# A change to a kernel

A Trainium2 kernel in raw Bass. Each change is traced through the code before it is run; then its result is given, and at the end why.

## The inputs

From the reference program:

~~~python
D_MODEL = 1024
BATCH = 1
SEQ = 512
DEPTH = 1
DEC_BATCH = 8
DEC_SEQ = 1
PAST_LEN = 2048
PAGE_SIZE = 128
ATT_HEADS = 8
ATT_HEAD_DIM = 64
ATT_WIDTH = ATT_HEADS * ATT_HEAD_DIM
MOBA_BLOCK = 256
MOBA_TOPK = 3
ATT_QUERY_CHUNK = 64
M_HEADS = 4
M_WIDTH = D_MODEL
M_V_DIM = M_WIDTH // M_HEADS
M_QK_DIM = M_V_DIM // 2
M_QK_WIDTH = M_HEADS * M_QK_DIM
M_CONV = 4
M_CHUNK = 64
NORM_EPS = 1e-6
NEG_SCORE = -1e30
COLUMN_WIDTHS = (ATT_WIDTH, ATT_WIDTH, ATT_WIDTH, ATT_WIDTH, 2 * M_QK_WIDTH, M_WIDTH, M_WIDTH, M_WIDTH,
                 2 * M_HEADS, D_MODEL, D_MODEL)
kernel_name = "moba_mlstm_gated_parallel_decoder_step"
F32 = jnp.float32
_drawn_inputs = setup_inputs
def setup_inputs(seed: int = 0) -> dict:
    key = jax.random.key(seed)
    ks = jax.random.split(key, 24)
    n_pages = PAST_LEN // PAGE_SIZE
    n_phys = (DEC_BATCH * n_pages * 5) // 4
    d_in = sum(COLUMN_WIDTHS)
    def nrm(k, shape, s=1.0):
        return s * jax.random.normal(k, shape, F32)
    page_table = jax.random.permutation(ks[0], n_phys)[:DEC_BATCH * n_pages]
    page_table = page_table.reshape(DEC_BATCH, n_pages).astype(jnp.int32)
    b_if = jnp.concatenate([nrm(ks[1], (DEPTH, M_HEADS), 0.1),
                            jnp.linspace(3.0, 6.0, M_HEADS, dtype=F32)[None] + nrm(ks[2], (DEPTH, M_HEADS), 0.1)],
                           axis=-1)
    return {
        "x_prompt": nrm(ks[3], (BATCH, SEQ, D_MODEL)),
        "x_sample": nrm(ks[4], (DEC_BATCH, DEC_SEQ, D_MODEL)),
        "cache_k": nrm(ks[5], (DEPTH, n_phys, PAGE_SIZE, ATT_HEADS, ATT_HEAD_DIM)),
        "cache_v": nrm(ks[6], (DEPTH, n_phys, PAGE_SIZE, ATT_HEADS, ATT_HEAD_DIM)),
        "state_C": nrm(ks[7], (DEPTH, DEC_BATCH, M_HEADS, M_V_DIM, M_QK_DIM)),
        "state_n": nrm(ks[8], (DEPTH, DEC_BATCH, M_HEADS, M_QK_DIM)),
        "state_m": nrm(ks[9], (DEPTH, DEC_BATCH, M_HEADS), 0.5),
        "state_conv": nrm(ks[10], (DEPTH, DEC_BATCH, M_CONV - 1, 2 * M_QK_WIDTH)),
        "page_table": page_table,
        "c_prompt": nrm(ks[11], (BATCH, D_MODEL)),
        "c_sample": nrm(ks[12], (DEC_BATCH, D_MODEL)),
        "w_ada": nrm(ks[13], (DEPTH, D_MODEL, 3 * D_MODEL), 0.5 * D_MODEL ** -0.5),
        "b_ada": nrm(ks[14], (DEPTH, 3 * D_MODEL), 0.02),
        "norm_g": 1.0 + nrm(ks[15], (DEPTH, D_MODEL), 0.05),
        "w_in": nrm(ks[16], (DEPTH, D_MODEL, d_in), D_MODEL ** -0.5),
        "b_if": b_if,
        "w_conv": nrm(ks[17], (DEPTH, M_CONV, 2 * M_QK_WIDTH), M_CONV ** -0.5),
        "b_conv": nrm(ks[18], (DEPTH, 2 * M_QK_WIDTH), 0.02),
        "m_norm_g": 1.0 + nrm(ks[19], (DEPTH, M_WIDTH), 0.05),
        "w_att": nrm(ks[20], (DEPTH, ATT_WIDTH, D_MODEL), ATT_WIDTH ** -0.5),
        "w_mlstm": nrm(ks[21], (DEPTH, M_WIDTH, D_MODEL), M_WIDTH ** -0.5),
        "w_out": nrm(ks[22], (DEPTH, D_MODEL, D_MODEL), D_MODEL ** -0.5),
        "final_g": 1.0 + nrm(ks[23], (D_MODEL,), 0.05),
    }
def setup_inputs(seed=0):
    import zlib
    import numpy as np
    out = dict(_drawn_inputs(seed))
    spreads = {}
    factors = {'cache_k': 8.0, 'cache_v': 8.0, 'm_norm_g': 8.0}
    for name, (base, spread) in spreads.items():
        noise = np.random.default_rng([zlib.crc32(name.encode()), seed]).standard_normal(out[name].shape)
        drawn = base * np.exp(spread * noise) if base else spread * noise
        out[name] = __import__('jax').numpy.asarray(drawn.astype(out[name].dtype))
    for name, factor in factors.items():
        out[name] = (out[name] * factor).astype(out[name].dtype)
    return out
~~~

## The kernel

This version passes the check below. Parts that the changes do not touch are left out, as marked.

~~~python
from contextlib import ExitStack
import concourse.bass as bass
from concourse import mybir
ALU = mybir.AluOpType
ACT = mybir.ActivationFunctionType
F32 = mybir.dt.float32
F32R = mybir.dt.float32r
I32 = mybir.dt.int32
AX = mybir.AxisListType.X
P = 128
D = 1024
KT = D // P
T = 512
TT = T // P
B = 8
NT = T + B
HALF = NT // 2
AH, DH = 8, 64
AW = AH * DH
# ... lines 20 to 25 stand in the diff
EPS = 1e-6
NEG = -1e30
SCALE = DH ** -0.5
KSCALE = MQ ** -0.5
# ... lines 30 to 42 left out
class Chain:
    def __init__(self, eng, sem):
        self.eng, self.sem, self.base, self.k = eng, sem, 0, 0
    def __call__(self, ins):
        ins.then_inc(self.sem, 1)
        self.k += 1
        self.eng.wait_ge(self.sem, self.base + self.k)
    def loop(self, i, per):
        self.start = self.base + self.k
        self.base, self.k, self.per = self.start + i * per, 0, per
    def end(self, trips):
        assert self.k == self.per, (self.k, self.per)
        self.base, self.k = self.start + trips * self.per, 0
def decoder_step(nc, I, O):
# ... lines 57 to 69 left out
    with ExitStack() as ctx:
        names = set()
        def sb(name, shape, dt=F32):
            return ctx.enter_context(nc.sbuf_tensor("sb_" + name, shape, dt))
        def sem(name):
            assert name not in names
            names.add(name)
            return ctx.enter_context(nc.semaphore(name))
        ps = ctx.enter_context(nc.psum_tensor("ps", [P, 8, 512], F32))
# ... lines 79 to 82 left out
        ident = sb("ident", [P, P])
# ... lines 84 to 90 stand in the diff
        groupsum = sb("groupsum", [P, 9])
# ... lines 92 to 102 left out
        with nc.sbuf_tensor("sb_gated", [P, 6240], F32) as gated:
# ... lines 104 to 108 left out
        modp = gated[:, 0:1024].rearrange("p (s n) -> p s n", s=2)
# ... lines 110 to 113 left out
        with nc.sbuf_tensor("sb_arenaA", [P, 10240], F32) as arenaA:
# ... lines 115 to 118 left out
        vpairs = (arenaA[:, 0:4096].rearrange("p (g n) -> p n g", n=AW),
                  arenaA[:, 4096:8704].rearrange("p (g n) -> p n g", n=AW))
        vhalf = arenaA[:, 8192:8704]
# ... lines 122 to 137 stand in the diff
            ap = arenaB[:, used[0]:used[0] + n]
            used[0] += n
            assert used[0] <= 11904, used
            return ap.rearrange(shape, **kw) if shape else ap
        vrow = work(P)[0:V_ROWS, :]
        xt = work(TT * D, "p (s n) -> p s n", s=TT)
# ... lines 144 to 160 left out
        v1 = work(TT * 257, "p (j n) -> p j n", j=TT)
        go = work(2 * NT, "p (u n) -> p u n", u=2)
        gz = work(2 * NT, "p (u n) -> p u n", u=2)
        wtF = work(4 * 640)
        sqh = cacc[:, :, :].rearrange("p e n -> p (e n)").rearrange("p (q n) -> p q n", q=TT)
        wt = wtF.rearrange("p (j n) -> p j n", n=640)
# ... lines 167 to 173 stand in the diff
        cS = work(2 * D, "p (s n) -> p s n", s=2)
        cW = (work(D), score)
        used[0] = 0
        oT = work(2 * NT, "p (s n) -> p s n", s=2)
        oS = work(2 * B, "p (s n) -> p s n", s=2)
# ... lines 179 to 186 left out
        xs2 = work(D)[0:B, :]
# ... lines 188 to 194 stand in the diff
        ss = sb("ss", [P, 5])
        rstd = sb("rstd", [P, 5])
        G = sb("G", [P, 5, 2 * MH])
        gf = sb("gf", [P, 5, MH])
        lf = sb("lf", [P, 5, MH])
        bc = sb("bc", [P, TT, MH])
        ec = sb("ec", [P, TT, MH])
        Mc = sb("Mc", [P, TT, MH])
# ... lines 203 to 211 stand in the diff
        mx = ps[:, 6, T - TT:T]
# ... lines 213 to 230 left out
        cvS = sb("cvS", [P, KT, B])
        cvP = sb("cvP", [P, KT, B])
        vS = sb("vS", [P, KT, B])
        goS = sb("goS", [P, KT, B])
        gzS = sb("gzS", [P, KT, B])
# ... lines 236 to 244 stand in the diff
        rbc = sb("rbc", [P, B, MH])
# ... lines 246 to 249 left out
        ld_c, ld_vec, ld_small, ld_x = (sem(n) for n in ("ld_c", "ld_vec", "ld_small", "ld_x"))
        ld_st, ld_n, ld_xo = (sem(n) for n in ("ld_st", "ld_n", "ld_xo"))
        ld_ada = [sem(f"ld_ada{i}") for i in range(2)]
        ld_w = [sem(f"ld_w{i}") for i in range(4)]
        ld_page = [sem(f"ld_page{i}") for i in range(KV_SLOTS)]
        ld_C = [sem(f"ld_C{i}") for i in range(2)]
        hi_done = sem("hi_done")
        lo_done = sem("lo_done")
        z_half = sem("z_half")
        z_done = sem("z_done")
        z_free = sem("z_free")
        page_free = [sem(f"page_free{i}") for i in range(KV_SLOTS)]
        pair_free = [sem(f"pair_free{i}") for i in range(2)]
        pool_mult = sem("pool_mult")
        consts, ss_set, c_silu, c_T, v_col = (
            sem(n) for n in ("consts", "ss_set", "c_silu", "c_T", "v_col"))
        ada_used, ada_ev, t_mod, mod_rdy, x_sq, x_var, x_std, x_nrm = (
            sem(n) for n in ("ada_used", "ada_ev", "t_mod", "mod_rdy", "x_sq", "x_var", "x_std", "x_nrm"))
        t_x, xT_act, xT_dve = (sem(n) for n in ("t_x", "xT_act", "xT_dve"))
        h_dve, h_hi, h_lo, qp_ev, q_mm, q_ev, if_hi, if_lo = (
            sem(n) for n in ("h_dve", "h_hi", "h_lo", "qp_ev", "q_mm", "q_ev", "if_hi", "if_lo"))
        gt_mm, gt_ev, g_mm, g_dve, g_act, g_pe, st_ev = (
            sem(n) for n in ("gt_mm", "gt_ev", "g_mm", "g_dve", "g_act", "g_pe", "st_ev"))
        selc_rdy, qbc_mm, qbc_rdy, qk_done, smx, sexp, rinv_rdy, pnorm, pt_mm, pt_ev, pt4_ev = (
            sem(n) for n in ("selc_rdy", "qbc_mm", "qbc_rdy", "qk_done", "smx", "sexp", "rinv_rdy", "pnorm", "pt_mm", "pt_ev",
                           "pt4_ev"))
        kn_mm, kn_ev, vn_mm, vn_ev, pv_done, ya_done = (
            sem(n) for n in ("kn_mm", "kn_ev", "vn_mm", "vn_ev", "pv_done", "ya_done"))
        sel_pe, sel_dve, sel_act, mx_read = sem("sel_pe"), sem("sel_dve"), sem("sel_act"), sem("mx_read")
        vsum_rdy, ys_mm, ys_ev, selm_rdy, mb_mm, w_exp, w_rdy, wsc_rdy = (
            sem(n) for n in ("vsum_rdy", "ys_mm", "ys_ev", "selm_rdy", "mb_mm", "w_exp", "w_rdy", "wsc_rdy"))
        cv_rdy, sg_rdy, st_mm, vt_mm, vt_ev, mpt_rdy, kt_mm, kw_rdy = (
            sem(n) for n in ("cv_rdy", "sg_rdy", "st_mm", "vt_mm", "vt_ev", "mpt_rdy", "kt_mm", "kw_rdy"))
# ... lines 283 to 288 stand in the diff
            sem(n) for n in ("fin_pe", "fin_dve", "fin_act", "ya_rdy", "ya_hi", "ym_hi", "ya_lo", "ym_lo"))
        uu_rdy, u_hi, u_lo, ot_act, ot_rdy, ot_mm, y_acc, y_sq, y_var, y_std, y_rdy, y_gain, y_act, q_lo, kq_lo = (
            sem(n) for n in ("uu_rdy", "u_hi", "u_lo", "ot_act", "ot_rdy", "ot_mm", "y_acc", "y_sq", "y_var", "y_std", "y_rdy", "y_gain", "y_act",
                               "q_lo", "kq_lo"))
        st_k, st_v, st_misc, st_pre, st_c, st_y = (
            sem(n) for n in ("st_k", "st_v", "st_misc", "st_pre", "st_c", "st_y"))
        st_C = [sem(f"st_C{i}") for i in range(2)]
        dve_chain, act_chain, pool_chain = sem("dve_chain"), sem("act_chain"), sem("pool_chain")
# ... lines 297 to 300 left out
        def _(sp):
# ... lines 302 to 319 left out
            sp.dma_start(cN[0:B, :], I["c_sample"]).then_inc(ld_c, 16)
            sp.dma_start(cN[B:B + 1, :], I["c_prompt"]).then_inc(ld_c, 16)
# ... lines 322 to 334 left out
            sp.dma_start(bif[:, :], I["b_if"][0:1].broadcast_to([P, 2 * MH])).then_inc(ld_small, 16)
            sp.dma_start(wif[:, :, :], w_in[:, :, CIF:CIF + 2 * MH]).then_inc(ld_small, 16)
            sp.dma_start(m0[:, :], I["state_m"][0]).then_inc(ld_small, 16)
            sp.dma_start(stC, I["state_conv"][0].rearrange("b j d -> (b j) d")).then_inc(ld_st, 16)
# ... lines 339 to 365 left out
            with sp.Fori(0, PAIRS - 1) as t:
# ... lines 367 to 373 stand in the diff
                    tile(j, n + j, ml_tile(j + 4, h) if j < 4 else following(j - 4, hh))
# ... lines 375 to 432 left out
        def _(pe):
            mm = nc.tensor.matmul
            tr = nc.tensor.transpose
# ... lines 436 to 548 left out
            def ptrans(e):
                for k, b, c in ((0, 4, 0), (1, 5, 0), (3, 5, 384), (2, 6, 0)):
                    for q in range(k, TT):
                        last = tr(ps[:, b, c + (q - k) * P:c + (q - k + 1) * P], prA[:, e, q, k * P:(k + 1) * P],
                                  ident[:, :])
                last.then_inc(pt_mm, 1)
            def pv(e):
                for k in range(TT):
                    last = mm(ps[DH * e:DH * e + DH, 7, k * P:T], vN[:, k, DH * e:DH * e + DH], pT[:, k, k * P:T],
                              start=(k == 0), stop=(k == TT - 1))
# ... lines 559 to 566 stand in the diff
                    ztile(0, n, hH, hL)
# ... lines 568 to 572 left out
                    ztile(1, n + 1, hH, hL)
# ... lines 574 to 580 stand in the diff
                        tok = slice(j * P, min((j + 1) * P, NT))
                        last = mm(ps[0:tok.stop - tok.start, 5, 8 * j:8 * j + 8], gT[:, tok], pairsum[:, :],
# ... lines 583 to 585 left out
                    pe.wait_ge(q_lo, 1)
# ... lines 587 to 590 left out
                else:
                    pe.wait_ge(g_dve, 3)
# ... lines 593 to 600 left out
                ztile(2, n + 2, hH, hL, parts=(0, 1) if before else (0,))
# ... lines 602 to 613 stand in the diff
                pe.wait_ge(ya_done, t + 1)
                for j in range(TT):
                    last = tr(ps[:, 7, j * P:(j + 1) * P], kT[:, j * P:(j + 1) * P], ident[:, :])
# ... lines 617 to 632 left out
                attention(t + 1, True)
# ... lines 634 to 640 stand in the diff
                    ztile(0, n, hH, hL)
# ... lines 642 to 654 left out
                if first:
                    pe.wait_ge(sel_dve, 4)
                    tr(ps[0:B * AH, 7, 0:P], mxA[:, :], ident[:, :]).then_inc(sel_pe, 1)
                    pe.wait_ge(sel_dve, 5)
                    mm(ps[:, 7, 128:192], ones[0:B * AH, :], dg64[:, :], start=True, stop=True).then_inc(sel_pe, 1)
# ... lines 660 to 672 left out
                if first:
                    pe.wait_ge(vt_ev, 2)
                    pe.wait_ge(sel_dve, 7)
                    mm(ps[:, 7, 256:320], ones[:, :], mxA[:, :], start=True, stop=True).then_inc(sel_pe, 1)
# ... lines 677 to 737 left out
            mm(ps[:, 7, :], ones[0:B, :], pend.rearrange("p b n -> p (b n)"), start=True, stop=True).then_inc(sel_pe, 1)
# ... lines 739 to 748 left out
            pe.wait_ge(sam_dve, 1)
            mm(ps[:, 7, 0:64], ones[0:B, :], dgS[:, :, :].rearrange("p b n -> p (b n)"), start=True, stop=True)\
                .then_inc(sam_pe, 1)
            for k in range(KT):
                last = tr(ps[0:11, 4 + k // 4, (k % 4) * P:(k % 4 + 1) * P], preS[:, k, :], ident[:, :])
            last.then_inc(sam_pe, 1)
# ... lines 755 to 761 stand in the diff
                at = (8 * (MH - 1) + s) * 32
                for g in range(STEP_PAGES):
                    last = mm(ps[32 * g:32 * g + 32, 6, :], score[:, at:at + 32], page[:, s % 4, g * AW:(g + 1) * AW],
# ... lines 765 to 775 left out
            pe.wait_ge(sam_act, 3)
            pe.wait_ge(kq_lo, 1)
            def key_query(e, t):
                pe.wait_ge(selg_rdy, 2 * t + e + 1)
                pe.wait_ge(kq_used, 2 * t + e + 1)
# ... lines 781 to 790 stand in the diff
                for e in range(2):
# ... lines 792 to 794 left out
            pe.wait_ge(sam_dve, 3)
            pe.wait_ge(kq_used, 2 + 6)
            mm(ps[:, 7, 64:96], ones[0:B, :], dgS[:, :, 0:MH], start=True, stop=True).then_inc(sam_pe, 1)
            pe.wait_ge(ya_lo, 1)
            for j in range(8):
                if j == 1:
                    pe.wait_ge(sam_dve, 4)
# ... lines 802 to 820 left out
            def out_turn(s, j):
# ... lines 822 to 825 left out
                tr(ps[0:B, 5 + 2 * s, 0:P], oT[:, s, T:NT], ident[:, :]).then_inc(ot_mm, 1)
# ... lines 827 to 854 left out
        def _(act):
            chain = Chain(act, act_chain)
            f = nc.scalar.activation
            def high(j, n, quad, ks=KT, after_short=False):
                act.wait_ge(ld_w[j % 4], 16 * (quad + 1))
                for half, used in ((0, z_done if after_short else z_half), (1, z_done)):
                    part = slice(half * ks // 2, (half + 1) * ks // 2)
# ... lines 862 to 872 left out
            def chunk(buf, i):
                return buf[:, bass.ds(i, 1), :].rearrange("p o n -> p (o n)")
# ... lines 875 to 911 left out
            def prompt_high(half):
                act.wait_ge(h_dve, 3 * half + 1)
                part = slice(4 * half, 4 * half + 4)
                f(hH[:, part, T:NT], hS[:, part, 0:B], ACT.Copy).then_inc(h_hi, 1)
# ... lines 916 to 938 left out
            def gate_rows():
                act.wait_ge(gt_mm, 1)
                f(halves(gT[:, 0:T]), ps[0:4 * MH, 4:6, 0:T // 2], ACT.Copy)
# ... lines 942 to 949 stand in the diff
                f(gf[:, :, :], gf[:, :, :], ACT.Ln, bias=1.0).then_inc(g_act, 1)
            def gate_exps():
                act.wait_ge(g_dve, 6)
                f(em[:, :, :], mt[:, :, :], ACT.Exp, scale=-1.0).then_inc(g_act, 1)
                act.wait_ge(g_dve, 7)
                f(aw[:, :, :], aw[:, :, :], ACT.Exp)
                f(gs[:, 2, :], gs[:, 1, :], ACT.Exp, scale=-1.0).then_inc(g_act, 1)
# ... lines 957 to 966 left out
            def normalise(e, t):
                act.wait_ge(rinv_rdy, 2 * t + e + 1)
                for q in range(TT):
                    last = f(prA[:, e, q, 0:(q + 1) * P], prA[:, e, q, 0:(q + 1) * P], ACT.Copy,
                             scale=rinv[:, e, q:q + 1])
# ... lines 972 to 979 left out
            def copy_out(e, t, before):
# ... lines 981 to 983 left out
                act.wait_ge(qbc_mm, 2 * t + e + 1)
# ... lines 985 to 1053 left out
            act.dma_start(O["k_s"].rearrange("o b q h d -> (o b q) (h d)"), ksN[:, 0, :]).then_inc(st_misc, 16)
            act.dma_start(O["v_s"].rearrange("o b q h d -> (o b q) (h d)"), ksN[:, 1, :]).then_inc(st_misc, 16)
            leave(1, T_ML + 3, mvT[:, 1, :], ACT.Copy, chunk(vS, 1))
            act.wait_ge(ya_done, 1 + PAIRS)
# ... lines 1058 to 1064 stand in the diff
                if e == 0:
                    ada_leave(5, 6, 4).then_inc(ada_ev, 1)
            high(2, T_ML + 6, T_ML // 4 + 1)
            leave(0, T_ML + 4, go[:, 0, :], ACT.Sigmoid, chunk(goS, 0))
# ... lines 1069 to 1071 left out
            def choice_weights():
                act.wait_ge(sel_dve, 6)
                f(score, score, ACT.Exp, scale=SCALE)
                f(selfp[:, :, :], selfp[:, :, :], ACT.Exp, scale=SCALE).then_inc(sel_act, 1)
            def sums_leave(h, bank, col):
                return f(yaS[:, :, bass.ds(2 * h - 2, 2)].rearrange("p c e -> p e c"),
                         ps[:, bank, col:col + 2 * PAIRS].rearrange("p (e c) -> p e c", e=2), ACT.Copy)
            def decays(h, first):
                act.wait_ge(mb_mm, h + 1)
# ... lines 1081 to 1087 stand in the diff
                if first:
                    choice_weights()
            def mlstm(h, first):
                n, quad = T_ML + 8 * h, T_ML // 4 + 2 * h
                if first:
                    decays(h, True)
                else:
# ... lines 1095 to 1103 left out
                    for e in range(2):
                        act.wait_ge(cv_rdy, 2 * h + e + 1)
                        f(qkc[:, e, :], ps[:, 4 + e, :], ACT.Silu).then_inc(sg_rdy, 1)
# ... lines 1107 to 1155 left out
            act.dma_start(O["conv_s"][0, :, 0:2, :], I["state_conv"][0, :, 1:3, :]).then_inc(st_misc, 16)
# ... lines 1157 to 1163 stand in the diff
            gate_leave(0, 0)
# ... lines 1165 to 1167 left out
            f(preN.rearrange("p (a n) -> p a n", a=2), ps[0:11, 4:6, :], ACT.Copy).then_inc(sam_act, 1)
            act.wait_ge(sam_act, 2)
            act.dma_start(O["conv_p"][0, 0], preN[0:3, :]).then_inc(st_pre, 16)
# ... lines 1171 to 1178 stand in the diff
            act.wait_ge(sam_pe, 4)
            f(kqr[:, 0:2 * AW], kqN[:, :], ACT.Copy).then_inc(sam_act, 1)
# ... lines 1181 to 1184 left out
            act.wait_ge(sam_dve, 3)
            act.dma_start(O["n_s"][0], nN).then_inc(st_misc, 16)
# ... lines 1187 to 1290 left out
        def _(pool):
            chain = Chain(pool, pool_chain)
            tt = nc.gpsimd.tensor_tensor
            def fill(ap, value, pattern, mult, op, other, base=0):
                chain(nc.gpsimd.memset(ap, value))
                return nc.gpsimd.affine_select(out=ap, in_=ap, compare_op=op, fill=other, base=base, pattern=pattern,
                                               channel_multiplier=mult)
            def low(j, n, ks=KT):
                for half in range(2):
                    part = slice(half * ks // 2, (half + 1) * ks // 2)
# ... lines 1301 to 1303 left out
            pool.sem_inc(lo_done, 8)
            for slot in range(KV_SLOTS):
                pool.sem_inc(page_free[slot], 1)
            pool.sem_inc(u_lo, 2)
            fill(ident[:, :], 0.0, [[-1, P]], 1, ALU.not_equal, 1.0).then_inc(consts, 1)
            nc.gpsimd.memset(cT, 0.0)
            chain(nc.gpsimd.memset(groupsum[:, :], 0.0))
            for g in range(4):
                chain(nc.gpsimd.affine_select(out=groupsum[:, :], in_=groupsum[:, :], compare_op=ALU.not_equal, fill=1.0,
                                              base=-32 * g, pattern=[[-1, 9]], channel_multiplier=1))
            pool.wait_ge(consts, 1)
            nc.gpsimd.memset(hS, 0.0).then_inc(consts, 1)
            nc.gpsimd.memset(ones[:, :], 1.0)
# ... lines 1317 to 1322 stand in the diff
            nc.gpsimd.memset(headsel[0:DH, 0, :], 1.0)
            chain(nc.gpsimd.memset(headsel[DH:P, 1, :], 1.0))
            chain(nc.gpsimd.memset(G[:, :, :], 0.0))
            chain(nc.gpsimd.memset(own_head[:, :], 0.0))
            for g in range(4):
                chain(nc.gpsimd.affine_select(out=own_head[:, :], in_=own_head[:, :], compare_op=ALU.not_equal, fill=1.0,
                                              base=-40 * g, pattern=[[-1, AH]], channel_multiplier=1))
            chain(fill(pairsum[:, :], 0.0, [[-1, 2 * MH]], 1, ALU.not_equal, 1.0))
            nc.gpsimd.affine_select(out=pairsum[:, :], in_=pairsum[:, :], compare_op=ALU.not_equal, fill=1.0,
                                    base=-2 * MH, pattern=[[-1, 2 * MH]], channel_multiplier=1).then_inc(consts, 1)
            for n in range(2):
# ... lines 1334 to 1342 stand in the diff
                four = page[:, s % 4, :].rearrange("p (g n) -> p g n", g=STEP_PAGES)
                for two in (four[:, 0:2], four[:, 2:4]):
                    last = tt(two, two, qbc[:, s // 4:s // 4 + 1, :].broadcast_to([P, 2, AW]), ALU.mult)
                last.then_inc(pool_mult, 1)
            def attention(t, first, last):
# ... lines 1348 to 1354 stand in the diff
                low(1, n + 5)
# ... lines 1356 to 1366 left out
            def causal_weights(h):
                diag = wt[:, :, 0:P]
                nc.gpsimd.affine_select(out=diag, in_=diag, compare_op=ALU.is_ge, fill=0.0, base=0,
                                        pattern=[[0, TT], [1, P]], channel_multiplier=-1).then_inc(w_rdy, 1)
# ... lines 1371 to 1374 left out
                   ALU.mult).then_inc(pool_mult, 1)
            pool.wait_ge(ya_done, 1 + PAIRS)
            nc.gpsimd.memset(v1[:, :, MV:MV + 1], 1.0).then_inc(v_one, 1)
            nc.gpsimd.memset(pre[:, :, 0:3], 0.0).then_inc(v_one, 1)
            for j in range(3):
                low(j, T_ML + 4 + j)
            pool.wait_ge(w_exp, 1)
            low(3, T_ML + 7)
# ... lines 1383 to 1411 left out
            tt(yaL[:, :, :], yaT, yaH[:, :, :].bitcast(F32), ALU.subtract).then_inc(ya_lo, 1)
# ... lines 1413 to 1458 left out
        def _(dve):
# ... lines 1460 to 1499 left out
            def low_part(k, half):
                dve.wait_ge(h_hi, k + 2 + half)
                tt(hL[:, k, 0:T], xT[:, k, :], hH[:, k, 0:T].bitcast(F32), ALU.subtract).then_inc(h_lo, 1)
            def prompt_half(half, bank):
                part = slice(4 * half, 4 * half + 4)
# ... lines 1505 to 1507 left out
                v.scalar_tensor_tensor(hscale[:, part, :], modT[:, 8 + 4 * half:12 + 4 * half, :], 1.0,
                                       over(vcol[:, V_G + 4 * half:V_G + 4 * half + 4], 9), ALU.add, ALU.mult).then_inc(mod_rdy, 2)
# ... lines 1510 to 1512 left out
                tt(hS[:, part, 0:B], hS[:, part, 0:B], modT[:, part, 0:B], ALU.add).then_inc(h_dve, 1)
                prompt_part(4 * half)
                dve.wait_ge(h_hi, 5 * half + 1)
                tt(hL[:, part, T:NT], hS[:, part, 0:B], hH[:, part, T:NT].bitcast(F32), ALU.subtract).then_inc(h_lo, 1)
# ... lines 1517 to 1523 left out
            def gates_in():
                dve.wait_ge(g_mm, 1)
                dve.wait_ge(ld_small, 64)
                tt(G[:, 0:TT, :], ps[:, 5, 0:32].rearrange("p (j n) -> p j n", n=8),
                   bif[:, :].unsqueeze(1).broadcast_to([P, TT, 8]), ALU.add)
                tt(G[0:B, TT, :], ps[0:B, 5, 32:40], bif[0:B, :], ALU.add).then_inc(g_dve, 1)
                dve.wait_ge(g_dve, 1)
# ... lines 1531 to 1546 stand in the diff
                tt(mt[:, :, :].rearrange("p j h -> p (j h)"), ps[:, 7, 0:16], bc[:, :, :].rearrange("p j h -> p (j h)"),
                   ALU.add).then_inc(g_dve, 1)
                chain(tt(gs[:, 0, :], lf[0:B, TT, :], m0[:, :], ALU.add))
                chain(tt(gs[:, 1, :], gs[:, 0, :], G[0:B, TT, 0:MH], ALU.max))
                tt(aw[:, 0, :], gs[:, 0, :], gs[:, 1, :], ALU.subtract)
                tt(aw[:, 1, :], G[0:B, TT, 0:MH], gs[:, 1, :], ALU.subtract).then_inc(g_dve, 1)
# ... lines 1553 to 1618 left out
            dve.wait_ge(consts, 3)
            for e in range(2):
                v.tensor_copy(selc[:, e, :], rowsel[:, e, :]).then_inc(selc_rdy, 1)
# ... lines 1622 to 1647 left out
            dve.sem_inc(sel_dve, 1)
# ... lines 1649 to 1651 left out
            dve.wait_ge(sel_pe, 1)
# ... lines 1653 to 1658 stand in the diff
            chain(v.tensor_reduce(bsum[:, :, :], ps[0:B, 7, 0:P].rearrange("p (n w h) -> p h n w", n=NBLK, w=2),
                                  AX, ALU.add))
# ... lines 1661 to 1677 left out
            bias_added(slice(16, 24), 6, 0).then_inc(mod_rdy, 1)
# ... lines 1679 to 1683 left out
            v.tensor_scalar(dg64[:, :], ident[0:B * AH, 0:B * AH], mx64[:, 0:1], None, ALU.mult).then_inc(sel_dve, 1)
            dve.wait_ge(sel_pe, 6)
            chain(tt(mx3, ps[:, 7, 128:192].rearrange("p (b h) -> p b h", b=B), selfp[:, :, :], ALU.max))
            dve.sem_inc(mx_read, 1)
            tt(by_bh, by_bh, over(mx3, PAGES), ALU.subtract)
            tt(selfp[:, :, :], selfp[:, :, :], mx3, ALU.subtract).then_inc(sel_dve, 1)
            def choice_sums():
                dve.wait_ge(sel_act, 2)
                v.tensor_reduce(mx3, by_bh, AX, ALU.add).then_inc(sel_dve, 1)
            def choice_total():
                dve.wait_ge(sel_pe, 7)
                chain(tt(mx3, ps[:, 7, 256:320].rearrange("p (b h) -> p b h", b=B), selfp[:, :, :], ALU.add))
                dve.sem_inc(mx_read, 1)
# ... lines 1697 to 1700 left out
            def value_pair(s, h, first):
                e, half = s // 4, s % 4 // 2
                dve.wait_ge(pool_mult, 3 * PAIRS - 1 + 8 * h + s + 2)
                if half == 0:
                    v.tensor_reduce(vhalf, vpairs[0], AX, ALU.add).then_inc(pair_free[0], 1)
# ... lines 1706 to 1709 left out
                v.tensor_reduce(vacc[e], vpairs[1], AX, ALU.add).then_inc(pair_free[1], 1)
                dve.wait_ge(pair_free[1], 2 * h + e + 1)
                dve.sem_inc(vsum_rdy, 1)
            def norm(h):
# ... lines 1714 to 1723 left out
                v.tensor_scalar(dl[:, 3, :], var, 1.0 / MV, EPS, ALU.mult, ALU.add).then_inc(rs1_rdy, 1)
# ... lines 1725 to 1727 left out
            def samples_joined():
                dve.wait_ge(g_act, 3)
# ... lines 1730 to 1736 stand in the diff
                    convolve(0, h)
                    convolve(1, h)
                if first:
# ... lines 1740 to 1780 left out
            chain(tt(goS[:, :, :], goS[:, :, :], over(vcol[:, V_MG:V_MG + KT], B), ALU.mult))
# ... lines 1782 to 1789 stand in the diff
            chain(tt(nT, nN, qS, ALU.mult))
            chain(v.tensor_reduce(dS[:, 0, :], nT, AX, ALU.add))
# ... lines 1792 to 1795 left out
            tt(dgS[:, :, 0:MH], dS[:, 2, :].unsqueeze(1).broadcast_to([B, B, MH]), over(ident[0:B, 0:B], MH), ALU.mult)\
                .then_inc(sam_dve, 1)
            dve.wait_ge(sam_pe, 4)
            tt(vacc[1].rearrange("p (h n) -> p h n", h=AH), ps[:, 6, :].rearrange("p (h n) -> p h n", h=AH),
               over(own_head[:, :], DH), ALU.mult).then_inc(vsum_rdy, 1)
# ... lines 1801 to 1807 stand in the diff
            for e in range(2):
                r = slice(DH * e, DH * e + DH)
# ... lines 1810 to 1814 left out
            dve.sem_inc(ya_rdy, 1)
            def new_state(e, t, leaving=None):
# ... lines 1817 to 1825 left out
                tt(cW[e], cW[e], cS[:, e], ALU.add).then_inc(cnew_rdy, 1)
# ... lines 1827 to 1832 left out
                v.tensor_reduce(Cq[:, :, bass.ds(2 * t + e, 1)].rearrange("p k o -> p (k o)"),
                                cS[:, e].rearrange("p (k n) -> p k n", k=KT), AX, ALU.add).then_inc(c_used, 1)
# ... lines 1835 to 1845 left out
            v.tensor_copy(rbc[:, :, :].rearrange("p b n -> p (b n)"), ps[:, 7, 64:96]).then_inc(sam_dve, 1)
# ... lines 1847 to 1898 left out
            def finish(i, number, std, whole=False):
                rows = B if whole else P
# ... lines 1901 to 1906 left out
                part = slice(0, D) if whole else second
# ... lines 1908 to 1966 left out
~~~

## The check

Each version is built for the chip and then run in the instruction-level simulator with its race detector on. The run must end, and the outputs must be finite and agree with the reference within bounds. A version can fail by a data race, a semaphore race, a deadlock, NaN or inf, wrong values, a read of memory that it has not written, or a refusal by the build. The simulator fills memory that was never written with NaN and refuses most reads of bytes that still belong to an earlier tile.

## Change 1, to the kernel above

~~~diff
--- before.py
+++ after.py
@@ -20,6 +20,8 @@
 PAIRS = AW // P
 LAST = PAIRS - 1
 MH, MQ, MV = 4, 128, 256
+LOW = 32
+SROWS, MROWS = LOW + B, LOW + MH
 PAGE, PAGES = 128, 16
 NBLK = 8
 TOPK = 3
@@ -84,7 +86,7 @@
         ones = sb("ones", [P, P])
         cmask = sb("cmask", [P, P])
         upper = sb("upper", [P, P])
-        rowsel = sb("rowsel", [B, B + 2, P])
+        rowsel = sb("rowsel", [SROWS, B + 2, P])
         colsel = sb("colsel", [P, B, B])
         earlier = sb("earlier", [B, NBLK, NBLK])
         headsel = sb("headsel", [P, 2, P])
@@ -122,16 +124,19 @@
         ada = arenaA[:, 0:8192].rearrange("p (s k n) -> p s k n", s=2, k=KT)
         yaH = sb("yaH", [P, PAIRS, NT], F32R)
         yaL = sb("yaL", [P, PAIRS, NT], F32R)
-        with nc.sbuf_tensor("sb_kqr", [B, 2304], F32R) as kqr:
+        with nc.sbuf_tensor("sb_kqr", [SROWS, 1280], F32R) as kqr:
             pass
-        selg = kqr[:, 2048:2304].rearrange("p (s n) -> p s n", s=2)
+        selg = kqr[:, 1024:1280].rearrange("p (s n) -> p s n", s=2)
         uL = sb("uL", [P, KT, NT], F32R)
         sb("arenaA_rest", [P, 10240 - 8320])
         with nc.sbuf_tensor("sb_arenaB", [P, 11904], F32) as arenaB:
             pass
-        sb("arenaB_rest", [P, 10620])
-        qsr = sb("qsr", [B, 1284], F32R)
-        selc = qsr[:, 1024:1280].rearrange("p (s n) -> p s n", s=2)
+        sb("arenaB_rest", [P, 10700])
+        tail = sb("tail", [SROWS, 1204], F32R)
+        qsr = tail[:, 436:948]
+        selc = tail[:, 948:1204].rearrange("p (s n) -> p s n", s=2)
+        MRr = tail[0:MROWS, 0:T]
+        selm = tail[0:MROWS, T:T + P]
         used = [0]
         vacc = (arenaA[:, 8704:9216], arenaB[:, 11392:11904])
         def work(n, shape=None, **kw):
@@ -167,7 +172,6 @@
         hn = wtF[:, 0:TT * 257].rearrange("p (j n) -> p j n", j=TT)
         kw = work(TT * P, "p (j n) -> p j n", j=TT)
         cout = work(3 * P)
-        selm = work(P)[0:MH, :]
         used[0] = 0
         sga = work(KT * NT, "p (k n) -> p k n", k=KT)
         sgm = work(KT * NT, "p (k n) -> p k n", k=KT)
@@ -188,7 +192,7 @@
         fg = work(D)
         osq = work(D)
         ssq = work(5 * KT, "p (c j) -> p c j", c=KT)
-        qsN = sb("qsN", [B, AW])
+        qsN = sb("qsN", [SROWS, AW])
         wif = sb("wif", [P, KT, 2 * MH])
         wif2 = sb("wif2", [P, KT, 4 * MH], F32R)
         pairsum = sb("pairsum", [4 * MH, 2 * MH])
@@ -203,9 +207,12 @@
         mt = sb("mt", [P, TT, MH])
         em = sb("em", [P, TT, MH])
         scr = sb("scr", [P, 1536])
-        eR = scr[0:MH, 0:T]
+        eR = scr[0:MROWS, 0:T]
+        groupsum2 = scr[:, 1024:1024 + SROWS]
+        ec2 = scr[:, 1072:1072 + TT * MROWS].rearrange("p (j n) -> p j n", j=TT)
+        cvS2 = scr[:, 0:KT * SROWS].rearrange("p (k n) -> p k n", k=KT)
         gT = scr[0:4 * MH, 0:NT]
-        MR = sb("MR", [MH, T])
+        MR = sb("MR", [MROWS, T])
         m0 = sb("m0", [B, MH])
         gs = sb("gs", [B, 4, MH])
         aw = sb("aw", [B, 2, MH])
@@ -236,9 +243,9 @@
         wsc = sb("wsc", [P, TT])
         dl = sb("dl", [P, 5, TT])
         ssm = sb("ssm", [P, TT])
-        kqN = sb("kqN", [B, 2 * AW])
-        ksN = kqN[:, :].rearrange("p (a n) -> p a n", a=2)
-        nN = qsN[:, :].rearrange("p (h n) -> p h n", h=MH)
+        kqN = sb("kqN", [SROWS, 2 * AW])
+        ksN = kqN[0:B, :].rearrange("p (a n) -> p a n", a=2)
+        nN = qsN[0:B, :].rearrange("p (h n) -> p h n", h=MH)
         nT = scr[0:B, 0:512].rearrange("p (h n) -> p h n", h=MH)
         dS = sb("dS", [B, 3, MH])
         abc = sb("abc", [P, B, 2 * MH])
@@ -283,6 +290,7 @@
         pv_mm, hn_ev, rs1_rdy, rs2_rdy, norm_rdy, cc_mm, c_ev, ht_mm, ym_done, v_one = (
             sem(n) for n in ("pv_mm", "hn_ev", "rs1_rdy", "rs2_rdy", "norm_rdy", "cc_mm", "c_ev", "ht_mm", "ym_done", "v_one"))
         sam_pe, sam_dve, sam_act, abc_rdy = sem("sam_pe"), sem("sam_dve"), sem("sam_act"), sem("abc_rdy")
+        mr_hi, mr_lo = sem("mr_hi"), sem("mr_lo")
         selg_rdy, kq_mm, cw_rdy, c_used, kq_used, cnew_rdy = (
             sem(n) for n in ("selg_rdy", "kq_mm", "cw_rdy", "c_used", "kq_used", "cnew_rdy"))
         fin_pe, fin_dve, fin_act, ya_rdy, ya_hi, ym_hi, ya_lo, ym_lo = (
@@ -367,7 +375,7 @@
                 attention(t, att_tile, t + 1)
             attention(PAIRS - 1, ml_tile, 0)
             sp.wait_ge(qbc_mm, 2 * PAIRS)
-            sp.dma_start(qsN[:, :], I["state_n"][0].rearrange("b h d -> b (h d)")).then_inc(ld_n, 16)
+            sp.dma_start(qsN[0:B, :], I["state_n"][0].rearrange("b h d -> b (h d)")).then_inc(ld_n, 16)
             def mlstm(h, following, hh):
                 n = T_ML + 8 * h + 4
                 for j in range(8):
@@ -559,8 +567,7 @@
                 return last
             def query_copy(e, t, bank):
                 pe.wait_ge(selc_rdy, 2 * t + e + 1)
-                mm(ps[:, bank, :], selc[:, e, :], qsr[:, 0:AW], start=True, stop=False)
-                mm(ps[:, bank, :], selc[:, e, :], qsr[:, AW:2 * AW], start=False, stop=True).then_inc(qbc_mm, 1)
+                mm(ps[:, bank, :], selc[:, e, :], qsr, start=True, stop=True).then_inc(qbc_mm, 1)
             def attention(t, before):
                 n = T_ATT + 4 * t
                 if before:
@@ -574,7 +581,8 @@
                 else:
                     pe.wait_ge(qp_ev, 1)
                     pe.wait_ge(st_ev, 1)
-                    mm(ps[0:B, 6, :], groupsum[:, 0:B], modp[:, 0, :], start=True, stop=True).then_inc(q_mm, 1)
+                    pe.wait_ge(consts, 3)
+                    mm(ps[0:SROWS, 6, :], groupsum2, modp[:, 0, :], start=True, stop=True).then_inc(q_mm, 1)
                     pe.wait_ge(consts, 3)
                     pe.wait_ge(gt_ev, 1)
                     for j in range(TT + 1):
@@ -602,12 +610,12 @@
                 if not before:
                     pe.wait_ge(g_dve, 4)
                     for j in range(TT):
-                        last = tr(ps[0:MH, 7, j * P:(j + 1) * P], ec[:, j, :], ident[:, :])
+                        last = tr(ps[0:MROWS, 7, j * P:(j + 1) * P], ec2[:, j, :], ident[:, :])
                     last.then_inc(g_pe, 1)
                     ztile(2, n + 2, hH, hL, parts=(1,))
                     pe.wait_ge(g_dve, 5)
                     for j in range(TT):
-                        last = tr(ps[:, 7, MH * j:MH * j + MH], MR[:, j * P:(j + 1) * P], ident[0:MH, 0:MH])
+                        last = tr(ps[:, 7, MH * j:MH * j + MH], MR[0:MH, j * P:(j + 1) * P], ident[0:MH, 0:MH])
                     last.then_inc(g_pe, 1)
                     ztile(3, n + 3, hH, hL, parts=(0,))
                     pe.wait_ge(g_dve, 6)
@@ -634,7 +642,8 @@
             def spread_max(h):
                 pe.wait_ge(selm_rdy, h + 1)
                 pe.wait_ge(c_ev, h + 1)
-                mm(ps[:, 7, :], selm, MR[:, :], start=True, stop=True).then_inc(mb_mm, 1)
+                pe.wait_ge(mr_lo, 1)
+                mm(ps[:, 7, :], selm, MRr, start=True, stop=True).then_inc(mb_mm, 1)
             def mlstm(h, first):
                 n = T_ML + 8 * h
                 if not first:
@@ -755,7 +764,7 @@
             ztile(2, T_GATE + 2, hH, hL)
             pe.wait_ge(sam_act, 2)
             for k in range(KT):
-                last = tr(ps[0:B, 4 + k // 4, (k % 4) * P:(k % 4 + 1) * P], cvS[:, (k + 4) % KT, :], ident[:, :])
+                last = tr(ps[0:SROWS, 4 + k // 4, (k % 4) * P:(k % 4 + 1) * P], cvS2[:, (k + 4) % KT, :], ident[:, :])
             last.then_inc(sam_pe, 1)
             def last_values(s):
                 pe.wait_ge(ld_page[s % 4], 64 * (8 + 2 * (MH - 1) + s // 4 + 1))
@@ -781,10 +790,7 @@
                 if e == 1:
                     pe.wait_ge(ys_ev, 1)
                 for a in range(2):
-                    for part in range(2):
-                        first = (2 * part + a) * AW
-                        last = mm(ps[:, 4 + 2 * e + a, :], selg[:, e, :], kqr[:, first:first + AW],
-                                  start=(part == 0), stop=(part == 1))
+                    last = mm(ps[:, 4 + 2 * e + a, :], selg[:, e, :], kqr[:, a * AW:(a + 1) * AW], start=True, stop=True)
                 last.then_inc(kq_mm, 1)
             with pe.Fori(0, 3) as t:
                 n = T_GATE + 4 * t + 4
@@ -942,8 +948,8 @@
                 f(gT[:, T:NT], ps[0:4 * MH, 5, T // 2:T // 2 + B], ACT.Copy).then_inc(gt_ev, 1)
             def sample_queries():
                 act.wait_ge(q_mm, 1)
-                f(qsr[:, 0:AW], ps[0:B, 6, :], ACT.Copy)
-                f(qsN[:, :], ps[0:B, 6, :], ACT.Copy).then_inc(q_ev, 1)
+                f(qsr, ps[0:SROWS, 6, :], ACT.Copy)
+                f(qsN[:, :], ps[0:SROWS, 6, :], ACT.Copy).then_inc(q_ev, 1)
             def gate_logs():
                 act.wait_ge(g_dve, 2)
                 chain(f(gf[:, :, :], gf[:, :, :], ACT.Exp))
@@ -1058,7 +1064,8 @@
             act.wait_ge(st_k, 16 * (1 + PAIRS))
             act.wait_ge(st_v, 16 * (1 + PAIRS))
             act.wait_ge(consts, 3)
-            f(selm, rowsel[0:MH, 0, :], ACT.Copy).then_inc(selm_rdy, 1)
+            f(MRr, MR[:, :], ACT.Copy).then_inc(mr_hi, 1)
+            f(selm, rowsel[0:MROWS, 0, :], ACT.Copy).then_inc(selm_rdy, 1)
             for e in range(2):
                 act.wait_ge(cv_rdy, e + 1)
                 f(qkc[:, e, :], ps[:, 4 + e, :], ACT.Silu).then_inc(sg_rdy, 1)
@@ -1081,7 +1088,7 @@
                 chain(f(dl[:, 0, 0:1], ps[:, 7, T - 1:T], ACT.Copy, scale=-1.0))
                 f(wsc[:, :], ec[:, :, bass.ds(h, 1)].rearrange("p j o -> p (j o)"), ACT.Exp, bias=dl[:, 0, 0:1])\
                     .then_inc(wsc_rdy, 1)
-                f(selm, chunk(rowsel[0:MH], h + 1), ACT.Copy).then_inc(selm_rdy, 1)
+                f(selm, chunk(rowsel[0:MROWS], h + 1), ACT.Copy).then_inc(selm_rdy, 1)
                 for k in range(TT):
                     last = f(wt[:, k, 0:T - k * P], ps[:, 7, k * P:T], ACT.Exp, bias=ec[:, k, bass.ds(h, 1)], scale=-1.0)
                 last.then_inc(w_exp, 1)
@@ -1157,7 +1164,8 @@
             def gate_leave(j, t):
                 leave(j, T_GATE + 4 * t + j, chunk((sga, sgm)[j % 2], 2 * t + j // 2), ACT.Sigmoid)
             act.wait_ge(sam_dve, 2)
-            f(cvS[:, :, :], cvS[:, :, :], ACT.Silu).then_inc(sam_act, 1)
+            f(cvS2[:, :, 0:B], cvS[:, :, :], ACT.Silu)
+            f(cvS2[:, :, LOW:LOW + B], cvS[:, :, :], ACT.Silu).then_inc(sam_act, 1)
             act.wait_ge(ym_done, 1 + MH)
             act.wait_ge(st_c, 32 * MH + 32)
             high(2, T_GATE + 2, T_GATE // 4)
@@ -1171,8 +1179,8 @@
             act.dma_start(O["conv_s"][0, :, 2, :], preN[3:11, :]).then_inc(st_pre, 16)
             act.wait_ge(sam_pe, 3)
             act.wait_ge(st_misc, 16 * 5)
-            f(kqN[:, 0:AW], ps[0:B, 4, :], ACT.Copy, scale=KSCALE)
-            f(kqN[:, AW:2 * AW], ps[0:B, 5, :], ACT.Copy).then_inc(sam_act, 1)
+            f(kqN[:, 0:AW], ps[0:SROWS, 4, :], ACT.Copy, scale=KSCALE)
+            f(kqN[:, AW:2 * AW], ps[0:SROWS, 5, :], ACT.Copy).then_inc(sam_act, 1)
             high(0, T_GATE + 4, T_GATE // 4 + 1)
             gate_leave(2, 0)
             act.wait_ge(sam_act, 3)
@@ -1317,6 +1325,12 @@
             chain(fill(cmask[:, :], 0.0, [[-1, P]], 1, ALU.is_ge, NEG))
             chain(fill(upper[:, :], 1.0, [[1, P]], -1, ALU.is_ge, 0.0))
             chain(fill(rowsel[:, :, :], 0.0, [[-1, B + 2], [0, P]], 1, ALU.not_equal, 1.0))
+            chain(nc.gpsimd.affine_select(out=rowsel[:, :, :], in_=rowsel[:, :, :], compare_op=ALU.not_equal, fill=1.0,
+                                          base=-LOW, pattern=[[-1, B + 2], [0, P]], channel_multiplier=1))
+            chain(nc.gpsimd.memset(groupsum2, 0.0))
+            nc.gpsimd.tensor_copy(groupsum2[:, 0:B], groupsum[:, 0:B])
+            chain(nc.gpsimd.tensor_copy(groupsum2[:, LOW:SROWS], groupsum[:, 0:B]))
+            chain(nc.gpsimd.memset(ec2, 0.0))
             chain(fill(colsel[:, :, :], 0.0, [[1, B], [-1, B]], 0, ALU.not_equal, 1.0))
             chain(fill(earlier[:, :, :], 1.0, [[1, NBLK], [-1, NBLK]], 0, ALU.is_gt, 0.0))
             chain(nc.gpsimd.memset(headsel[:, :, :], 0.0))
@@ -1334,9 +1348,6 @@
                 low(n, n)
             pool.wait_ge(if_hi, 1)
             tt(wif2[:, :, 2 * MH:4 * MH], wif[:, :, :], wif2[:, :, 0:2 * MH].bitcast(F32), ALU.subtract).then_inc(if_lo, 1)
-            def query_low():
-                pool.wait_ge(q_ev, 1)
-                tt(qsr[:, AW:2 * AW], qsN[:, :], qsr[:, 0:AW].bitcast(F32), ALU.subtract).then_inc(q_lo, 1)
             def key_step(s, t):
                 pool.wait_ge(ld_page[s % 4], 64 * (2 * t + s // 4 + 1))
                 pool.wait_ge(qbc_rdy, 2 * t + s // 4 + 1)
@@ -1348,7 +1359,6 @@
                 n = T_ATT + 4 * t
                 if first:
                     low(2, n + 2)
-                    query_low()
                     low(3, n + 3)
                 low(0, n + 4)
                 key_step(3, t)
@@ -1531,16 +1541,21 @@
                 fg_ = G[:, :, MH:2 * MH]
                 chain(v.tensor_scalar(gf[:, :, :], fg_, -1.0, None, ALU.mult))
                 tt(gf[:, :, :], gf[:, :, :], fg_, ALU.min).then_inc(g_dve, 1)
+                dve.wait_ge(q_ev, 1)
+                rows = slice(LOW, SROWS)
+                tt(qsr[rows], qsN[rows, :], qsr[rows].bitcast(F32), ALU.subtract).then_inc(q_lo, 1)
                 dve.wait_ge(g_act, 1)
                 v.scalar_tensor_tensor(lf[:, :, :], fg_, 0.0, gf[:, :, :], ALU.min, ALU.subtract).then_inc(g_dve, 1)
                 dve.wait_ge(g_dve, 3)
             def gate_sums():
                 dve.wait_ge(g_pe, 1)
                 chain(v.tensor_copy(bc[:, :, :].rearrange("p j h -> p (j h)"), ps[:, 7, 0:16]))
-                tt(ec[:, :, :], G[:, 0:TT, 0:MH], bc[:, :, :], ALU.subtract).then_inc(g_dve, 1)
+                for dst in (ec[:, :, :], ec2[:, :, 0:MH], ec2[:, :, LOW:MROWS]):
+                    last = tt(dst, G[:, 0:TT, 0:MH], bc[:, :, :], ALU.subtract)
+                last.then_inc(g_dve, 1)
             def gate_max():
                 dve.wait_ge(g_pe, 2)
-                chain(v.tensor_copy(eR, ps[0:MH, 7, :]))
+                chain(v.tensor_copy(eR, ps[0:MROWS, 7, :]))
                 v.tensor_tensor_scan(MR[:, :], eR, eR, 0.0, ALU.max, ALU.max).then_inc(g_dve, 1)
             def gate_stabilisers():
                 dve.wait_ge(g_pe, 3)
@@ -1653,6 +1668,8 @@
             chain(v.tensor_copy(selfp[:, :, :].rearrange("p b (t e) -> p e t b", e=2),
                                 ps[:, 4, 0:64].rearrange("p (e t b) -> p e t b", e=2, t=PAIRS)))
             dve.wait_ge(sel_act, 1)
+            dve.wait_ge(mr_hi, 1)
+            tt(MRr[LOW:MROWS], MR[LOW:MROWS, :], MRr[LOW:MROWS].bitcast(F32), ALU.subtract).then_inc(mr_lo, 1)
             convolve(0, 0)
             convolve(1, 0)
             dve.wait_ge(sel_pe, 3)
@@ -1730,7 +1747,9 @@
                 awf = aw[:, :, :].rearrange("p a h -> p (a h)")
                 tt(dgS[:, :, :], awf.unsqueeze(1).broadcast_to([B, B, 2 * MH]), over(ident[0:B, 0:B], 2 * MH), ALU.mult)\
                     .then_inc(sam_dve, 1)
-                tt(cvS[:, :, :], cvS[:, :, :], cvP[:, :, :], ALU.add).then_inc(sam_dve, 1)
+                v.memset(cvS2, 0.0)
+                chain(tt(cvS[:, :, :], cvS[:, :, :], cvP[:, :, :], ALU.add))
+                dve.sem_inc(sam_dve, 1)
             def mlstm(h, first):
                 n = T_ML + 8 * h
                 if not first:
@@ -1782,8 +1801,8 @@
             tt(goS[:, :, :], goS[:, :, :], gzS[:, :, :], ALU.mult)
             dve.wait_ge(sam_act, 3)
             dve.wait_ge(ld_n, 16)
-            kS = kqN[:, 0:AW].rearrange("p (h n) -> p h n", h=MH)
-            qS = kqN[:, AW:2 * AW].rearrange("p (h n) -> p h n", h=MH)
+            kS = kqN[0:B, 0:AW].rearrange("p (h n) -> p h n", h=MH)
+            qS = kqN[0:B, AW:2 * AW].rearrange("p (h n) -> p h n", h=MH)
             tt(nT, kS, over(aw[:, 1, :], MQ), ALU.mult)
             chain(tt(nN, nN, over(aw[:, 0, :], MQ), ALU.mult))
             chain(tt(nN, nN, nT, ALU.add))
@@ -1801,7 +1820,9 @@
             for e in range(2):
                 v.tensor_copy(selg[:, e, :], rowsel[:, e, :]).then_inc(selg_rdy, 1)
             dve.wait_ge(sam_act, 4)
-            tt(kqr[:, 2 * AW:4 * AW], kqN[:, :], kqr[:, 0:2 * AW].bitcast(F32), ALU.subtract).then_inc(kq_lo, 1)
+            low_rows = slice(LOW, SROWS)
+            tt(kqr[low_rows, 0:2 * AW], kqN[low_rows, :], kqr[low_rows, 0:2 * AW].bitcast(F32), ALU.subtract)\
+                .then_inc(kq_lo, 1)
             dve.wait_ge(ys_ev, 1)
             sp_t = selfp[:, :, :].rearrange("p b (t e) -> p e t b", e=2)
             inv_t = mxA[:, :].rearrange("p (b t e) -> p e t b", b=B, e=2)
~~~

### Trace

1. Inventory of the hunks.
- Constants: `LOW = 32`, `SROWS = 40`, `MROWS = 36`. `rowsel`, `qsN`, `kqN` and `MR` grow in partitions only.
- `kqr` shrinks to 1280 columns and `selg` moves to 1024:1280. `tail` [40, 1204] replaces `qsr` and holds `qsr`, `selc`, `MRr` and `selm`; `selm` leaves `work`.
- `scr` gains views `groupsum2`, `ec2` and `cvS2`. New semaphores: `mr_hi`, `mr_lo`.
- SP: the state_n load goes to `qsN[0:B]`.
- PE: one matmul in place of a high and low pair for query, max and key/query; wider transposes into banks 7, 4 and 5; the bank 6 product grows to 40 rows.
- ACT: wider copies, a new `MRr` copy, two Silu writes.
- Pool: a second diagonal, `groupsum2`, `ec2` zeroed; `query_low` removed.
- DVE: low parts for `qsr`, `MRr` and `kqr`, two more `ec2` writes, `cvS2` zeroed.

2. Space. `arenaB_rest` plus `tail` is 10700 + 1204 = 11904, as 10620 + 1284 was. `kqr` lies under `uL`. A tensor's partition count does not change its per-partition bytes, so nothing grows.

3. Views in `tail`. `MRr` is 0:512, `selm` 512:640, `qsr` 436:948, `selc` 948:1204. `MRr` and `selm` overlap `qsr`. Can ACT write `MRr` while a query copy still reads `qsr`? ACT waits `qbc_mm` up to 2t+e+1 in `copy_out`, and `ya_done, 1 + PAIRS` precedes the new copy. With t = 3, e = 1 that is `qbc_mm` 8, the last. Closed.

4. Views in arenaB. `tail` starts at about column 10700; `MRr`+`selm` are about 10700:11340 and live through all heads. Does an mLSTM work buffer reach 10700? Printed pieces are v1 1028, go 1040, gz 1040, wtF 2560, kw 512, cout 384: 6564. The other allocations are left out, so the end is not provable here; removing `selm` lowers it by 128. `vacc[1]` at 11392 is above `selm`. In the next phase sga and sgm take 4160 each and cS 2048, so `cW[0]` is at 10368:11392 over `MRr`. The last `selm` write (h = 3) precedes the `w_exp` exponentials on ACT, and the gate phase on ACT waits `ym_done, 1 + MH`; the wait before the C load is not printed.

5. `rowsel`. The first fill sets p = n; the added `affine_select` with base −32 sets p = n + 32 and keeps the rest. Both are chained. Row 33 selects with row 1 for n = 1. For n = 8 the second row would be 40, outside the tensor, but only n up to 7 names a sample or a pair, and `selm` at h = 3 takes n = 4 without needing it.

6. `groupsum2`: zeroed and waited for, then copies to columns 0:8 and 32:40. Does PE read it too early? The added `pe.wait_ge(consts, 3)` stands directly before the matmul, and increment 3 comes after later chained Pool work. Result rows 8..31 of bank 6 are zeros, so `qsr` and `qsN` are finite in all 40 rows.

7. Query low part. DVE waits `q_ev, 1` and subtracts on rows 32:40, leaving row n the rounded value and row n+32 the remainder; `selc` adds them. Both SBUF inputs start in one quadrant, so the VectorE hang condition about inputs in different quadrants does not arise.
Could the move from Pool to DVE close a cycle? PE issues q_mm, then the g_mm group, then `pe.wait_ge(q_lo, 1)`. DVE needs g_mm, then q_ev; `g_dve` 2 is raised before the q_ev wait, so `gate_logs` can run in either order relative to `sample_queries`. No cycle in the printed lines. Removed with `query_low` is only Pool's q_ev wait; Pool no longer reads those buffers.

8. Gate maxima. `ec2` columns are 0:4 and 32:36 from DVE, 4:32 from the Pool memset. Is that memset before DVE's writes? DVE waits `g_pe, 1`, which follows PE's `consts, 3`, which follows the chained memset. The transpose writes ps[0:36, 7], so `eR` and `MR` have 36 finite rows. `gT` overlaps `eR` at columns 0:512, but its reads by PE end at g_mm, before `g_pe` 2. `MR[0:MH]` still feeds the small transposes.

9. `MRr`. ACT's earlier waits on `g_dve` 6 and 7 order it behind the scan. ACT raises `mr_hi`; DVE waits 1, subtracts rows 32:36 and raises `mr_lo`; `spread_max` waits `mr_lo, 1`. Does ACT need DVE work after that wait to reach the copy? The printed waits are `ya_done`, `st_k`, `st_v` and `consts`; `cv_rdy` comes after the copy. DVE's earlier waits here are `sel_pe` 1 and `sel_act` 1, and PE's printed bank 7 selection work (`sel_dve` 4) depends on DVE work past `mr_lo`. Both matmul operands are now F32R and written through F32R views.

10. `selg`. It moves from arenaA column 6208 to 5184 (yaH 2080 + yaL 2080 + 1024), so possibly to another page slot. Can PE still be reading that page? DVE waits `sam_pe, 4` and reads bank 6, the `last_values` result, before the selg copies, so those reads have ended. ACT writes `kqr` after the same count, as its own line says.

11. `cvS2`, 0:320 of `scr`. The memset has no increment; the following add does, and the chain waits for that before `sem_inc(sam_dve)` makes it 2. VectorE's queue is strict FIFO, so the zeros precede. ACT then fills 0:8 and 32:40 behind `sam_dve, 2`. `nT` shares `scr[0:8, 0:512]`, but is written after `sam_act, 3`, which follows `sam_pe, 3`, the end of the transposes. Other users of `scr` 0:320 in that window, or of 1024:1216 early on, are not printed. `cvS` itself is no longer Silu'd; the printed reader now takes `cvS2`.

12. Key/query. ACT fills `kqN` and `kqr` in 40 rows, 8..31 zero. DVE waits `sam_act, 4`, subtracts on rows 32:40 and raises `kq_lo`; PE waits `kq_lo, 1` before `key_query`. For a = 0 and 1 the columns are 0:512 and 512:1024, clear of `selg`. `sam_act` counts stay 1 (cvS2), 2 (preN), 3 (kqN), 4 (kqr).

13. `qsN[0:B]` is reloaded after `qbc_mm` 8, which follows `q_lo`, so the low subtraction has read it. `nN`, `ksN`, `kS` and `qS` are all cut to 0:B, so shapes match their 8-row partners.

14. Weighing. No fault is found on the printed lines. The riskiest new access is `MRr` and `selm` living in `tail` through the mLSTM phase. Against earlier query reads they are closed by ACT's waits up to `qbc_mm` 8; against work buffers the decisive total is not printed. The unprinted users of `scr` are the second risk. The forecast is a pass, with a race through a shared buffer the likeliest alternative.

Verdict before the run: it passes the check (chance of passing: 79 in 100).

### Result

The version passed the check. It also gave the right result on a Trainium2 chip.

## Why change 1 passed

A near version failed with a data race:

~~~text
RaceCondition: Serialization hazard (Pool instruction with Q7 core 2 reading SBUF partitions 32-47 then Pool instruction with Q7 core 0 reading SBUF partitions 32-47): the earlier instruction is Pool instruction #49 and engine Pool is only synchronized with Pool instructions through #47 when the current instruction issues; two Q7 cores both reading, or both writing, the same 16 SBUF partitions at the same time can corrupt data and hang the Pool engine (seen on trn2 hardware). Make the Pool engine wait for the earlier instruction's completion before it issues the current one.
Earlier instruction:
[cut]
~~~

From that version to this one:

~~~diff
--- before.py
+++ after.py
@@ -1349,8 +1349,4 @@
             pool.wait_ge(if_hi, 1)
             tt(wif2[:, :, 2 * MH:4 * MH], wif[:, :, :], wif2[:, :, 0:2 * MH].bitcast(F32), ALU.subtract).then_inc(if_lo, 1)
-            def query_low():
-                pool.wait_ge(q_ev, 1)
-                rows = slice(LOW, SROWS)
-                tt(qsr[rows], qsN[rows, :], qsr[rows].bitcast(F32), ALU.subtract).then_inc(q_lo, 1)
             def key_step(s, t):
                 pool.wait_ge(ld_page[s % 4], 64 * (2 * t + s // 4 + 1))
@@ -1364,5 +1360,4 @@
                 if first:
                     low(2, n + 2)
-                    query_low()
                     low(3, n + 3)
                 low(0, n + 4)
@@ -1392,6 +1387,4 @@
             nc.gpsimd.memset(v1[:, :, MV:MV + 1], 1.0).then_inc(v_one, 1)
             nc.gpsimd.memset(pre[:, :, 0:3], 0.0).then_inc(v_one, 1)
-            pool.wait_ge(mr_hi, 1)
-            tt(MRr[LOW:MROWS], MR[LOW:MROWS, :], MRr[LOW:MROWS].bitcast(F32), ALU.subtract).then_inc(mr_lo, 1)
             for j in range(3):
                 low(j, T_ML + 4 + j)
@@ -1549,4 +1542,7 @@
                 chain(v.tensor_scalar(gf[:, :, :], fg_, -1.0, None, ALU.mult))
                 tt(gf[:, :, :], gf[:, :, :], fg_, ALU.min).then_inc(g_dve, 1)
+                dve.wait_ge(q_ev, 1)
+                rows = slice(LOW, SROWS)
+                tt(qsr[rows], qsN[rows, :], qsr[rows].bitcast(F32), ALU.subtract).then_inc(q_lo, 1)
                 dve.wait_ge(g_act, 1)
                 v.scalar_tensor_tensor(lf[:, :, :], fg_, 0.0, gf[:, :, :], ALU.min, ALU.subtract).then_inc(g_dve, 1)
@@ -1673,4 +1669,6 @@
                                 ps[:, 4, 0:64].rearrange("p (e t b) -> p e t b", e=2, t=PAIRS)))
             dve.wait_ge(sel_act, 1)
+            dve.wait_ge(mr_hi, 1)
+            tt(MRr[LOW:MROWS], MR[LOW:MROWS, :], MRr[LOW:MROWS].bitcast(F32), ALU.subtract).then_inc(mr_lo, 1)
             convolve(0, 0)
             convolve(1, 0)
~~~

The place that could most easily break is the low part of each split operand, which sits in partitions 32 and up. This version computes `qsr[rows]` with `rows = slice(LOW, SROWS)`, and `MRr[LOW:MROWS]`, on DVE.

The near version issued the same two subtractions on Pool: `query_low()` between `low(2, n + 2)` and `low(3, n + 3)`, and the `MRr` line after two memsets. Pool's Q7 cores count from an operand's start partition. A full-height instruction has core 2 on partitions 32-47, while an operand that starts at 32 puts core 0 there.

The Trainium skill, on the GPSIMD engine, says consecutive Pool instructions are no barrier between cores; the rule on two cores reading the same 16 partitions comes from the message. `pool.wait_ge(q_ev, 1)` waits for ACT, not for Pool's previous instruction. The message gives the earlier instruction only by its number, #49, so the pair is likely the last subtraction of `low(2, n + 2)` and `query_low`; `low`'s body is partly left out. Whether the `MRr` line alone fails is not run.

Moving both to DVE removes the hazard. The Pool instructions that this change adds, on `rowsel`, `groupsum2` and `ec2`, all start at partition 0. The older `headsel[DH:P, 1, :]` memset follows a chained full memset and one confined to partitions 0 to 63, and is itself chained.

The trace in hindsight. The forecast was right. Step 7 comes nearest to deciding it: it follows the query subtraction to DVE, finds no cycle through `q_lo` and the `g_dve` counts, and checks the quadrants. Step 9 asks about a cycle for `MRr`, but not about quadrants. Two details are false, and neither bears on the verdict. Step 1 lists the max among the matmuls that replace a high and low pair, but `spread_max` was one matmul on `MR` before the change as well. Step 13 says that the low subtraction has read `qsN[0:B]` before the reload, but that subtraction reads rows 32:40 and not the reloaded rows. No step asks what the 32-partition start would mean on Pool, nor checks that the added Pool instructions start at partition 0; that was the near version's fault, and this version does not have it. Steps 4 and 11 left the arenaB extent, the C load's wait and other users of `scr` to unprinted lines, and step 10's page slot is a guess. The pass settles them for the check, and the chip's right result shows no harm there.

To carry over. When a change places rows at a nonzero start partition, check which engine works on them: a Pool instruction there, next to a full-height Pool instruction with no wait on Pool's own completion, puts two Q7 cores on the same 16 partitions.
